# A change to a kernel

A Trainium2 kernel in raw Bass. Each change is traced through the code before it is run; then its result is given, and at the end why.

## The inputs

From the reference program:

~~~python
D_MODEL = 1024
BATCH = 1
SEQ = 512
DEPTH = 1
HEAD_DIM = 64
A_HEADS = 8
A_WIDTH = A_HEADS * HEAD_DIM
DECAY_LORA = 64
ICLR_LORA = 64
GATE_LORA = 160
GN_EPS = 64e-5
B_HEADS = 8
B_WIDTH = B_HEADS * HEAD_DIM
MOBA_BLOCK = 256
MOBA_TOP_K = 3
MOBA_Q_CHUNK = 16
FFN_HIDDEN = ((8 * D_MODEL // 3 + 255) // 256) * 256
RMS_EPS = 1e-6
SHIFT_WIDTH = 3 * A_WIDTH + DECAY_LORA + ICLR_LORA + GATE_LORA
PROJ_WIDTH = SHIFT_WIDTH + 3 * B_WIDTH + 2 * D_MODEL
kernel_name = "hybrid_rwkv7_moba_gated_block"
_drawn_inputs = setup_inputs
def setup_inputs(seed: int = 0) -> dict:
    key = jax.random.key(seed)
    ks = jax.random.split(key, 22)
    L = DEPTH
    f32 = jnp.float32
    def nrm(k, shape, scale):
        return jax.random.normal(k, shape, f32) * scale
    return {
        "x": nrm(ks[0], (BATCH, SEQ, D_MODEL), 1.0),
        "norm_mix_g": 1.0 + nrm(ks[1], (L, D_MODEL), 0.02),
        "w_in": nrm(ks[2], (L, D_MODEL, PROJ_WIDTH), D_MODEL ** -0.5),
        "mu_shift": jax.random.uniform(ks[3], (L, SHIFT_WIDTH), f32),
        "w0": jax.random.uniform(ks[4], (L, A_WIDTH), f32, -6.0, 0.0),
        "w_decay_up": nrm(ks[5], (L, DECAY_LORA, A_WIDTH), 0.5 * DECAY_LORA ** -0.5),
        "a0": nrm(ks[6], (L, A_WIDTH), 0.5),
        "w_iclr_up": nrm(ks[7], (L, ICLR_LORA, A_WIDTH), ICLR_LORA ** -0.5),
        "w_gate_up": nrm(ks[8], (L, GATE_LORA, A_WIDTH), GATE_LORA ** -0.5),
        "k_k": 0.85 + nrm(ks[9], (L, A_WIDTH), 0.05),
        "k_a": 1.0 + nrm(ks[10], (L, A_WIDTH), 0.05),
        "r_k": nrm(ks[11], (L, A_HEADS, HEAD_DIM), 0.1),
        "ln_x_w": 1.0 + nrm(ks[12], (L, A_WIDTH), 0.02),
        "ln_x_b": nrm(ks[13], (L, A_WIDTH), 0.02),
        "w_up_a": nrm(ks[14], (L, A_WIDTH, D_MODEL), A_WIDTH ** -0.5),
        "w_up_b": nrm(ks[15], (L, B_WIDTH, D_MODEL), B_WIDTH ** -0.5),
        "w_o": nrm(ks[16], (L, D_MODEL, D_MODEL), D_MODEL ** -0.5),
        "norm_ffn_g": 1.0 + nrm(ks[17], (L, D_MODEL), 0.02),
        "w_ffn_in": nrm(ks[18], (L, D_MODEL, 2 * FFN_HIDDEN), D_MODEL ** -0.5),
        "w_ffn_out": nrm(ks[19], (L, FFN_HIDDEN, D_MODEL), FFN_HIDDEN ** -0.5),
        "norm_final_g": 1.0 + nrm(ks[20], (D_MODEL,), 0.02),
    }
def setup_inputs(seed=0):
    import zlib
    import numpy as np
    out = dict(_drawn_inputs(seed))
    spreads = {}
    factors = {'norm_mix_g': 3.801,
     'w_decay_up': 7.212,
     'k_k': 27.079,
     'k_a': 3.041,
     'ln_x_w': 61.998,
     'ln_x_b': 59.278,
     'norm_ffn_g': 11.659,
     'norm_final_g': 8.763}
    for name, (base, spread) in spreads.items():
        noise = np.random.default_rng([zlib.crc32(name.encode()), seed]).standard_normal(out[name].shape)
        drawn = base * np.exp(spread * noise) if base else spread * noise
        out[name] = __import__('jax').numpy.asarray(drawn.astype(out[name].dtype))
    for name, factor in factors.items():
        out[name] = (out[name] * factor).astype(out[name].dtype)
    return out
~~~

## The kernel

This version passes the check below. Parts that the changes do not touch are left out, as marked.

~~~python
from contextlib import ExitStack
import concourse.bass as bass
from concourse import mybir
F32 = mybir.dt.float32
F32R = mybir.dt.float32r
U32 = mybir.dt.uint32
ALU = mybir.AluOpType
ACT = mybir.ActivationFunctionType
AX = mybir.AxisListType
P = 128
D = 1024
T = 512
KD = D // P
TT = T // P
HD = 64
AW = 512
NP_ = AW // P
NH = AW // HD
GL = 160
GH = GL // 2
# ... lines 21 to 28 left out
C_WD, C_GD = 1536, 1664
C_Q = 1824
# ... lines 31 to 38 stand in the diff
U_WO = 51
# ... lines 40 to 45 stand in the diff
_at = 0
for _n, _k in (("mu", 12), ("mu_wa", 1), ("mu_g", 2), ("w0", 4), ("a0", 4), ("k_k", 4), ("k_a", 4),
               ("r_k", 4), ("ln_w", 4), ("ln_b", 4), ("g_mix", 8), ("g_ffn", 8)):
    PC[_n] = (_at, _k)
    _at += _k
NPAR = _at
def build(nc, x, norm_mix_g, w_in, mu_shift, w0, w_decay_up, a0, w_iclr_up, w_gate_up, k_k, k_a, r_k,
# ... lines 53 to 55 left out
    w_in, w_up_a, w_up_b, w_o = w_in[0], w_up_a[0], w_up_b[0], w_o[0]
    w_ffn_in, w_ffn_out = w_ffn_in[0], w_ffn_out[0]
    with ExitStack() as ctx:
        at = [(nc.sbuf_base + 31) // 32 * 32]
        top = [0]
        def sb(name, shape, dt=F32):
            t = nc.alloc_sbuf_tensor_at(name, shape, dt, offset=at[0])
            n = 4
            for s in shape[1:]:
                n *= s
            at[0] += (n + 31) // 32 * 32
            top[0] = max(top[0], at[0])
            assert at[0] <= nc.sbuf_usable_end, (name, at[0])
            return t
        def sem(name):
            return ctx.enter_context(nc.semaphore(name))
        PS = ctx.enter_context(nc.psum_tensor("PS", [P, 8, 512], F32))
        ident = sb("ident", [P, P])
        blk1 = sb("blk1", [P, P])
        par = sb("par", [P, NPAR])
        omka = sb("omka", [P, 4])
        hT_hi = sb("hT_hi", [P, KD, T], F32R)
        hT_lo = sb("hT_lo", [P, KD, T], F32R)
        wraw = sb("wraw", [P, NRAW, 1024])
        w_hi = sb("w_hi", [P, NSPL, 1024], F32R)
        w_lo = sb("w_lo", [P, NSPL, 1024], F32R)
        ss = sb("ss", [P, 3, TT])
        rstd = sb("rstd", [P, 3, TT])
        base = at[0]
# ... lines 85 to 90 stand in the diff
        prow = sb("prow", [P, P])
        tmpi = sb("tmpi", [P, P])
        at[0] = mixers
        rkvT = sb("rkvT", [P, 12, T])
        wupda = sb("wupda", [P, AW])
        wupg = sb("wupg", [GH, 2, AW])
        loraT = sb("loraT", [P, T])
        gdT = sb("gdT", [GH, 2, T])
        m_st = sb("m_st", [P, P])
        m_si = sb("m_si", [P, 2, P])
# ... lines 101 to 111 stand in the diff
        V_tok = sb("V_tok", [P, AW])
        B_tok = sb("B_tok", [P, AW])
# ... lines 114 to 146 left out
        at[0] = mixers
# ... lines 148 to 150 left out
        V_b = sb("V_b", [P, TT, AW])
# ... lines 152 to 163 left out
        at[0] = mixed
# ... lines 165 to 169 left out
        at[0] = base
# ... lines 171 to 176 left out
        at[0] = base
        xn2 = sb("xn2", [P, TT, D])
        junk2 = sb("junk2", [P, D])
        at[0] = base
# ... lines 181 to 185 left out
        w_loaded = [sem(f"w_loaded{i}") for i in range(NRAW)]
        w_hi_ready = sem("w_hi_ready")
        w_lo_ready = sem("w_lo_ready")
        w_used = sem("w_used")
# ... lines 190 to 204 left out
        hlo_ready = sem("hlo_ready")
        raw_ready = sem("raw_ready")
        rawd_ready = sem("rawd_ready")
        mixed_ready = sem("mixed_ready")
        lora_ready = sem("lora_ready")
        zeros_ready = sem("zeros_ready")
# ... lines 211 to 214 left out
        nrm2_ready = sem("nrm2_ready")
# ... lines 216 to 219 left out
        sg_ready = sem("sg_ready")
        a_ready = sem("a_ready")
# ... lines 222 to 246 left out
        bonv_ready = sem("bonv_ready")
        gate_mm = sem("gate_mm")
        gate_ready = sem("gate_ready")
# ... lines 250 to 257 left out
        yT_ready = sem("yT_ready")
# ... lines 259 to 261 left out
        vb_ready = sem("vb_ready")
# ... lines 263 to 286 left out
        prod_ready = sem("prod_ready")
# ... lines 288 to 295 left out
        def pc(name, i=0, n=None):
            o, k = PC[name]
            return par[:, o + i:o + i + (k if n is None else n)]
        def wide(col, n=P):
            return col.unsqueeze(2).to_broadcast([P, col.shape[1], n])
        def first(t, b):
# ... lines 302 to 307 stand in the diff
        @block.sync
        def _(sp):
            def start_unit(u, fourth):
                slot = fourth % NRAW
                if not isinstance(u, int) or u >= NRAW:
                    sp.wait_ge(w_lo_ready, u - NRAW + 1)
                return slot
            def load_cols(u, fourth, w, c0, n=P, k0=0):
                slot = start_unit(u, fourth)
                dst = wraw[:, slot, 0:8 * n].rearrange("p (k c) -> p k c", k=8)
                src = w.rearrange("(k p) c -> p k c", p=P)
                for h in range(2):
                    sp.dma_start(dst[:, 4 * h:4 * h + 4, :], src[:, 4 * h:4 * h + 4, bass.ds(c0, n)])\
                      .then_inc(w_loaded[slot], 16)
            def load_rows(u, fourth, w, r0):
                slot = start_unit(u, fourth)
                for h in range(2):
                    sp.dma_start(wraw[:, slot, 512 * h:512 * h + 512],
# ... lines 326 to 343 stand in the diff
                for h in range(2):
                    sp.dma_start(wraw[:, slot, 512 * h:512 * h + 512],
                                 w_in[(2 * j + h) * P:(2 * j + h + 1) * P, C_VB:C_VB + AW])\
                      .then_inc(w_loaded[slot], 16)
            sp.wait_ge(yalo_ready, TT)
            for t in range(TT):
                sp.dma_start(x2[:, t, :], xd[:, t, :]).then_inc(x_again, 16)
            for p in range(NP_):
                load_cols(U_QK + 2 * p, U_QK + 2 * p, w_in, C_Q + P * p)
                load_cols(U_QK + 2 * p + 1, U_QK + 2 * p + 1, w_in, C_KB + P * p)
            with sp.Fori(1, 3) as i1:
                for m in range(4):
                    u = U_GU - 12 + 12 * i1 + 3 * m
                    f = U_GU + 3 * m
                    load_cols(u, f, w_in, C_GA - 4 * P + (4 * i1 + m) * P)
                    load_cols(u + 1, f + 1, w_in, C_GB - 4 * P + (4 * i1 + m) * P)
                    slot = start_unit(u + 2, f + 2)
                    dst = wraw[:, slot, :].rearrange("p (k c) -> p k c", k=8)
# ... lines 362 to 378 left out
            sp.wait_ge(w_used, N_UNITS)
            sp.dma_start(gfin[:], norm_final_g.partition_broadcast(P)).then_inc(gfin_loaded, 16)
            for t in range(TT):
                sp.wait_ge(fin_ready, t + 1)
                sp.dma_start(outd[:, t, :], fin[:, t % 2, :]).then_inc(out_done[t % 2], 16)
            for i in range(2):
                sp.wait_ge(out_done[i], 16 * TT // 2)
        @block.gpsimd
        def _(pool):
# ... lines 388 to 394 left out
            rows = ((mu_shift[0, 0:1536], "mu", P), (mu_shift[0, C_WD:C_WD + P], "mu_wa", P),
                    (mu_shift[0, C_GD:C_GD + GL], "mu_g", GH), (w0[0], "w0", P), (a0[0], "a0", P),
                    (k_k[0], "k_k", P), (k_a[0], "k_a", P), (r_k[0].rearrange("h d -> (h d)"), "r_k", P),
                    (ln_x_w[0], "ln_w", P), (ln_x_b[0], "ln_b", P), (norm_mix_g[0], "g_mix", P),
                    (norm_ffn_g[0], "g_ffn", P))
            for src, name, wdt in rows:
                o, k = PC[name]
                pool.dma_start(prow[o:o + k, 0:wdt], src.rearrange("(r c) -> r c", c=wdt)).then_inc(par_loaded, 16)
            link(pool.memset(tmpi[:], 1.0))
            link(pool.affine_select(out=ident[:], in_=tmpi[:], compare_op=ALU.is_equal, fill=0.0, base=0,
                                    pattern=[[-1, P]], channel_multiplier=1))
            link(pool.memset(blk1[:], 0.0))
# ... lines 407 to 415 stand in the diff
            link(pool.memset(m_si[:], 1.0))
            for i in range(2):
                link(pool.affine_select(out=m_si[:, i, :], in_=m_si[:, i, :], compare_op=ALU.is_ge, fill=0.0,
                                        base=i - 1, pattern=[[1, P]], channel_multiplier=-1))
# ... lines 420 to 422 left out
            for li, b in enumerate([1] + LEVELS[:-1]):
# ... lines 424 to 426 left out
                link(pool.affine_select(out=f, in_=f, compare_op=ALU.is_ge, fill=0.0, base=-b,
                                        pattern=[[-2 * b, nq], [0, b]], channel_multiplier=1))
                link(pool.affine_select(out=f, in_=f, compare_op=ALU.is_ge, fill=0.0, base=2 * b - 1,
                                        pattern=[[2 * b, nq], [0, b]], channel_multiplier=-1))
                link(pool.memset(v[:, :, 1, :], 0.0))
                link(pool.affine_select(out=lmask[:, li, :], in_=lmask[:, li, :], compare_op=ALU.not_equal, fill=1.0,
                                        base=0, pattern=[[-1, P]], channel_multiplier=1))
            for fill, base_ in ((-1.0, 0), (1.0, -1)):
                if fill < 0:
# ... lines 436 to 443 stand in the diff
            pool.memset(MT_rb[:, :, 1, :], 0.0)
            pool.memset(LK_rk[:], 0.0).then_inc(zeros_ready, 1)
            def keys(c):
# ... lines 447 to 452 stand in the diff
                par_ = c % 2
                cs = slice(c * P, (c + 1) * P)
                r_c, k_c = rkvT[:, 0:4, cs], rkvT[:, 4:8, cs]
                pool.wait_ge(a_ready, c + 1)
                link(pool.tensor_tensor(kp[:], aT[:], wide(pc("k_a")), ALU.mult))
# ... lines 458 to 460 left out
                link(pool.tensor_tensor(X[:], X[:], wide(x63[:]), ALU.subtract))
                pool.tensor_tensor(sg[:], X[:], sg[:], ALU.subtract).then_inc(P_ready, 1)
# ... lines 463 to 469 left out
                pool.tensor_tensor(Bt[:], Bt[:], En[:], ALU.mult)
# ... lines 471 to 476 stand in the diff
                    pool.wait_ge(bonus_mm, c)
# ... lines 478 to 484 left out
                pool.tensor_tensor(rk[:], rk[:], wide(pc("r_k")), ALU.mult).then_inc(rk_ready, 1)
# ... lines 486 to 503 left out
            def after_y3(c):
                pool.wait_ge(yT_ready, c + 1)
                pool.wait_ge(bonv_ready, c + 1)
                link(pool.tensor_tensor(yT[:], yT[:], bonv[:], ALU.add))
                pool.wait_ge(gate_ready, c + 1)
# ... lines 509 to 528 left out
            link(pool.affine_select(out=dist[:], in_=sc[:, 0, :], compare_op=ALU.is_ge, fill=BIG, base=T - P,
                                    pattern=[[-1, T]], channel_multiplier=1))
# ... lines 531 to 536 left out
            with pool.Fori(0, KD // 2) as i:
# ... lines 538 to 542 left out
        def _(act):
            def split_hi(u, fourth):
                s = fourth % NRAW
                act.wait_ge(w_loaded[s], (u - fourth % NRAW) // NRAW * 32 + 32 if isinstance(u, int)
                            else (u - s) * (32 // NRAW) + 32)
                if not isinstance(u, int) or u >= NSPL:
                    act.wait_ge(w_used, u - NSPL + 1)
                act.activation(w_hi[:, fourth % NSPL, :], wraw[:, s, :], ACT.Copy).then_inc(w_hi_ready, 1)
            def squares(src, junk_, which, t, ready):
                act.wait_ge(*ready)
                if which or t:
                    act.wait_ge(ss_ready, which * TT + t)
                act.activation(junk_[:], src[:, t, :], ACT.Square, accum_out=ss[:, which, t:t + 1])\
                   .then_inc(ss_ready, 1)
            def std(k):
                act.wait_ge(ms_ready, k + 1)
                act.activation(rstd[:, k // TT, k % TT:k % TT + 1], ss[:, k // TT, k % TT:k % TT + 1], ACT.Sqrt)\
# ... lines 560 to 564 left out
            split_hi(0, 0)
            split_hi(1, 1)
            def h_hi(which, name):
                for k in range(KD):
                    act.wait_ge(xT_ready, which * KD + k + 1)
                    if which == 0 and k == 0:
                        act.wait_ge(par_ready, 1)
# ... lines 572 to 597 stand in the diff
                    ins = act.activation(sg[:, p, :], cols(2, "p (a b) -> p a b", b=P)[:, p, :], ACT.Sigmoid,
                                         bias=pc("w0", p, 1))
                ins.then_inc(sg_ready, 1)
                act.wait_ge(za_mm, c + 1)
                if c:
                    act.wait_ge(B_K_ready, c)
                for p in range(NP_):
                    ins = act.activation(aT[:, p, :], cols(3, "p (a b) -> p a b", b=P)[:, p, :], ACT.Sigmoid,
                                         bias=pc("a0", p, 1))
                ins.then_inc(a_ready, 1)
            def exps(c):
                act.wait_ge(X_ready, c + 1)
                if c > 1:
                    act.wait_ge(gg_ready, c - 1)
                act.activation(gmid[:], x63[:], ACT.Exp, scale=-CDEC).then_inc(gmid_ready, 1)
                act.wait_ge(P_ready, c + 1)
                if c:
                    act.wait_ge(kkE_R_ready, c)
                    act.wait_ge(rk_ready, c)
                act.activation(Ep[:], X[:], ACT.Exp, scale=-CDEC)
                act.activation(En[:], X[:], ACT.Exp, scale=CDEC)
                act.activation(Ee[:], sg[:], ACT.Exp, scale=-CDEC).then_inc(E_ready, 1)
            def norms(c):
                act.wait_ge(nrm2_ready, c + 1)
                act.activation(rinv[:], rinv[:], ACT.Sqrt).then_inc(nrm_ready, 1)
            def tokens(c):
                for i, (dst, bank) in enumerate(((V_tok, 2), (B_tok, 3), (K_tok, 0))):
# ... lines 625 to 628 left out
                    act.activation(dst[:], PS[:, bank, :], ACT.Copy).then_inc(tok_ready, 1)
            def merge(c, li, half):
# ... lines 631 to 635 left out
                if li < 5:
                    act.activation(first(Tm[:, hs, :], b), z[:, 0], ACT.Copy)
                    act.activation(second(TmT[:, hs, :], b), z[:, 1], ACT.Copy).then_inc(T_ready, 1)
                else:
                    act.activation(TmT[0:HD, hs, HD:P], PS[0:HD, 6 + half, 0:256].rearrange("p (h d) -> p h d", d=HD),
                                   ACT.Copy).then_inc(T_ready, 1)
            def minus_u(c):
                for half in range(2):
# ... lines 644 to 647 left out
                    act.activation(U_sb[:, 4 * half:4 * half + 4, :],
                                   PS[:, 6 + half, 0:256].rearrange("p (h d) -> p h d", d=HD), ACT.Copy,
                                   scale=-1.0).then_inc(U_ready, 1)
            def gate_out(c):
# ... lines 652 to 654 left out
                act.activation(gsb[:].rearrange("p a b -> p (a b)"), PS[:, 3, :], ACT.Copy).then_inc(gate_ready, 1)
# ... lines 656 to 658 left out
            def y_affine(c):
# ... lines 660 to 662 left out
                for p in range(NP_):
                    ins = act.activation(yT[:, p, :], cols(1, "p (a b) -> p a b", b=P)[:, p, :], ACT.Identity,
                                         bias=pc("ln_b", p, 1), scale=pc("ln_w", p, 1))
                ins.then_inc(yT_ready, 1)
# ... lines 667 to 675 stand in the diff
                if c:
# ... lines 677 to 679 left out
                if more:
                    sigmoids(c + 1)
                merge(c, 1, 0)
                merge(c, 1, 1)
                if more:
                    norms(c + 1)
# ... lines 686 to 691 left out
                if more:
                    exps(c + 1)
                for li in range(4, 6):
                    merge(c, li, 0)
                    merge(c, li, 1)
# ... lines 697 to 710 stand in the diff
                    split_hi(u + 2, u + 2)
                    act.wait_ge(w_used, u + 1)
                    if p >= 2:
                        act.wait_ge(s_done, 8 * (p - 1))
                    act.activation(dst[:, p % 2, :], PS[:, i, :], ACT.Copy, scale=scale).then_inc(qk_ready, 1)
# ... lines 716 to 730 left out
            def ob_hi(p):
                act.wait_ge(obf_ready, p + 1)
                act.activation(obT_hi[:, p, :], obf[:], ACT.Copy).then_inc(obhi_ready, 1)
# ... lines 734 to 746 left out
            with act.Fori(0, 2) as i:
                for m in range(4):
# ... lines 749 to 751 left out
                    for g in range(2):
                        split_hi(u + 2 + g, f + 2 + g)
                        act.wait_ge(w_used, u + g + 1)
# ... lines 755 to 766 left out
            with act.Fori(0, FT // 2) as i:
                for j in range(2):
# ... lines 769 to 771 left out
                    act.wait_ge(w_used, u + 1)
                    act.activation(sgf[:, j, :], PS[:, 2 * j, :], ACT.Sigmoid).then_inc(sgf_ready, 1)
                    split_hi(u + 3, f + 3)
                    act.wait_ge(prod_ready, 2 * i + j + 3)
                    act.activation(act_hi[:, bass.ds(2 * i + j, 1), :], prod[:, j:j + 1, :], ACT.Copy)\
                       .then_inc(acthi_ready, 1)
            with act.Fori(0, (FT - 2) // 4) as i:
                for j in range(4):
                    split_hi(U_FO + 2 + 4 * i + j, U_FO + 2 + j)
            act.wait_ge(w_used, N_UNITS)
            for m in range(1, KD, 2):
                act.activation(zT[:, m, :], PS[:, m, :], ACT.Copy).then_inc(zT_ready, 1)
# ... lines 784 to 787 left out
        def _(dve):
# ... lines 789 to 792 left out
                dve.wait_ge(dve_order, n[0])
            def split_lo(u, fourth):
                s, q = fourth % NRAW, fourth % NSPL
                dve.wait_ge(w_hi_ready, u + 1)
                dve.tensor_tensor(w_lo[:, q, :], wraw[:, s, :], w_hi[:, q, :].bitcast(F32), ALU.subtract)\
                   .then_inc(w_lo_ready, 1)
            def mean_square(which, t):
                k = which * TT + t
                dve.wait_ge(ss_ready, k + 1)
                s = ss[:, which, t:t + 1]
                dve.tensor_scalar(s, s, 1.0 / D, RMS_EPS, ALU.mult, ALU.add).then_inc(ms_ready, 1)
            def norm(src, dst, which, t):
# ... lines 805 to 809 left out
                if dst is not None:
                    dve.tensor_scalar(dst[:, t, :], src[:, t, :], r, None, ALU.mult).then_inc(xn_ready, 1)
            def h_lo(which, name):
                for k in range(KD):
                    dve.wait_ge(hhi_ready, which * KD + k + 1)
                    dve.scalar_tensor_tensor(out=hT_lo[:, k, :], in0=PS[:, k, :], scalar=pc(name, k, 1),
                                             in1=hT_hi[:, k, :].bitcast(F32), op0=ALU.mult, op1=ALU.subtract)\
                       .then_inc(hlo_ready, 1)
            dve.wait_ge(par_T, 1)
            dve.tensor_copy(par[:], PS[:, 7, 0:NPAR]).then_inc(par_ready, 1)
            dve.wait_ge(par_ready, 1)
            dve.tensor_scalar(omka[:], pc("k_a"), -1.0, 1.0, ALU.mult, ALU.add).then_inc(omka_ready, 1)
            for t in range(TT):
# ... lines 823 to 853 stand in the diff
                   .then_inc(nrm2_ready, 1)
            def key_norm2(c):
                dve.wait_ge(nrm_ready, c + 1)
                dve.reciprocal(rinv[:], rinv[:]).then_inc(rinv_ready, 1)
            def decay_sums(c):
                dve.wait_ge(sg_ready, c + 1)
                if c:
                    dve.wait_ge(E_ready, c)
                link(dve.tensor_tensor_scan(X[:].rearrange("p a b -> p (a b)"), resets[:],
                                            sg[:].rearrange("p a b -> p (a b)"), 0.0, ALU.mult, ALU.add))
                if c:
                    dve.wait_ge(gmid_ready, c)
                dve.tensor_copy(x63[:], X[:, :, HD - 1]).then_inc(X_ready, 1)
            def scores(c):
                for q in range(10):
# ... lines 869 to 872 left out
                    if q < 2:
                        dst = M_ts[:, 4 * odd:4 * odd + 4, :]
                        mask = m_st[:].unsqueeze(1).to_broadcast([P, 4, P])
                        src = cols(q % 4, "p (h t) -> p h t", h=4)
                    else:
                        h = 4 * odd + 2 * ((q - 2) % 4 // 2)
                        dst = (MT_rb if q < 6 else LK_rk)[:, h:h + 2]
                        mask = m_si[:].unsqueeze(1).to_broadcast([P, 2, 2, P])
                        src = cols(q % 4, "p (h k t) -> p h k t", h=2, k=2)
                    dve.copy_predicated(out=dst, mask=mask.bitcast(U32), data=src).then_inc(score_ready, 1)
# ... lines 883 to 908 left out
            def bonus(c):
# ... lines 910 to 912 left out
                dve.tensor_tensor(bonv[:], cols(2, "p (a b) -> p a b", b=P), rkvT[:, 8:12, c * P:(c + 1) * P],
                                  ALU.mult).then_inc(bonv_ready, 1)
# ... lines 915 to 942 left out
            def ya_lo(c):
                cs = slice(c * P, (c + 1) * P)
# ... lines 945 to 954 stand in the diff
                first_merge(c)
# ... lines 956 to 959 left out
                if more:
                    key_norm(c + 1)
                    decay_sums(c + 1)
                merge(c, 2, 0)
                merge(c, 2, 1)
                if more:
                    key_norm2(c + 1)
# ... lines 967 to 976 left out
                    state(c)
# ... lines 978 to 985 stand in the diff
                    u = U_QK + 2 * p + i
                    split_lo(u + 2, u + 2)
            def score_bias(h, t):
# ... lines 989 to 994 left out
                dve.tensor_tensor_reduce(sc[:, k % 2, 0:w], PS[:, 2 + k % 2, 0:w], alibi[:, h % 2, T - w:T],
# ... lines 996 to 1029 left out
            dve.memset(ss[:, 0, 0:1], 0.0).then_inc(gmul_ready, 2)
            with dve.Fori(0, 2) as i:
                for m in range(4):
# ... lines 1033 to 1036 left out
                    for g in range(3):
                        split_lo(u + 2 + g, f + 2 + g)
                    dve.wait_ge(sgate_ready, 2 * k + 2)
                    dve.wait_ge(w_used, u + 3)
# ... lines 1041 to 1043 left out
                    dve.tensor_tensor(mixT_lo[:, bass.ds(k, 1), :], msum[:, m % 2:m % 2 + 1, :],
                                      mixT_hi[:, bass.ds(k, 1), :].bitcast(F32), ALU.subtract)\
# ... lines 1046 to 1051 stand in the diff
                dve.tensor_tensor(x2[:, t, :].rearrange("p (a b) -> p a b", a=2),
                                  x2[:, t, :].rearrange("p (a b) -> p a b", a=2), PS[:, 2 * t:2 * t + 2, :],
                                  ALU.add).then_inc(x2_ready, 1)
            for t in range(TT):
# ... lines 1056 to 1062 stand in the diff
                    f = U_FI + 2 * j
                    k = 2 * i + j
                    split_lo(u + 2, f + 2)
                    dve.wait_ge(sgf_ready, k + 1)
                    dve.tensor_tensor(gact[:, j, :], sgf[:, j, :], PS[:, 2 * j, :], ALU.mult).then_inc(gact_ready, 1)
                    split_lo(u + 3, f + 3)
                    dve.wait_ge(gact_ready, k + 1)
                    dve.wait_ge(w_used, u + 2)
                    dve.tensor_tensor(prod[:, j, :], gact[:, j, :], PS[:, 2 * j + 1, :], ALU.mult)\
                       .then_inc(prod_ready, 1)
                    dve.wait_ge(acthi_ready, k + 1)
                    dve.tensor_tensor(act_lo[:, bass.ds(k, 1), :], prod[:, j:j + 1, :],
                                      act_hi[:, bass.ds(k, 1), :].bitcast(F32), ALU.subtract)\
                       .then_inc(actlo_ready, 1)
            with dve.Fori(0, (FT - 2) // 4) as i:
                for j in range(4):
                    split_lo(U_FO + 2 + 4 * i + j, U_FO + 2 + j)
            dve.wait_ge(w_used, N_UNITS)
# ... lines 1081 to 1096 left out
        def _(pe):
            def three(out_, a_hi, a_lo, b_hi, b_lo, start, stop):
                pe.matmul(out_, a_hi, b_hi, start=start, stop=False)
                pe.matmul(out_, a_hi, b_lo, start=False, stop=False)
                return pe.matmul(out_, a_lo, b_hi, start=False, stop=stop)
            def project(u, fourth, bank, width=P, act_=(hT_hi, hT_lo), k0=0, nk=KD, fresh=None):
                q = fourth % NSPL
                for k in range(nk):
                    if fresh is not None:
                        pe.wait_ge(hlo_ready, fresh + k + 1)
                    w = slice((k0 + k) * width, (k0 + k + 1) * width)
                    ins = three(PS[0:width, bank, :], w_hi[:, q, w], w_lo[:, q, w], act_[0][:, k, :],
                                act_[1][:, k, :], k == 0, k == nk - 1)
                return ins
            def take(u):
                pe.wait_ge(w_lo_ready, u + 1)
            def transposes(which, src):
                for t in range(TT):
                    pe.wait_ge(xn_ready, which * TT + t + 1)
                    for k in range(KD):
# ... lines 1117 to 1119 left out
            pe.wait_ge(consts, 1)
            pe.wait_ge(par_loaded, 16 * 12)
# ... lines 1122 to 1141 stand in the diff
                    pe.wait_ge(tok_ready, 3 * c)
                else:
                    pe.wait_ge(lora_ready, 2)
                    pe.wait_ge(lora_w_loaded, 48)
                for p in range(NP_):
                    ins = pe.matmul(PS[:, 2, p * P:(p + 1) * P], wupda[0:HD, p * P:(p + 1) * P], loraT[0:HD, cs],
                                    start=True, stop=True)
                ins.then_inc(z_mm, 1)
                for p in range(NP_):
                    ins = pe.matmul(PS[:, 3, p * P:(p + 1) * P], wupda[HD:P, p * P:(p + 1) * P], loraT[HD:P, cs],
                                    start=True, stop=True)
# ... lines 1153 to 1160 stand in the diff
                par_ = c % 2
                pe.wait_ge(B_K_ready, c + 1)
                pe.wait_ge(kkE_R_ready, c + 1)
                def bank_free(q):
                    if q >= 4:
                        pe.wait_ge(score_ready, 10 * c + q - 3)
# ... lines 1167 to 1173 stand in the diff
                    for i in range(4 if q < 2 else 2):
                        for odd in range(2):
# ... lines 1176 to 1232 left out
            def solve(c):
# ... lines 1234 to 1250 left out
                pe.wait_ge(sg_ready, min(c + 2, TT))
                pe.matmul(PS[:, 2, :], blk1[:], rk[:].rearrange("p a b -> p (a b)"), start=True, stop=True)\
                  .then_inc(bonus_mm, 1)
                pe.wait_ge(a_ready, min(c + 2, TT))
# ... lines 1255 to 1267 left out
            def state(c):
                pe.wait_ge(U_ready, 2 * c + 2)
                if c + 1 < TT:
                    pe.wait_ge(nrm2_ready, c + 2)
# ... lines 1272 to 1278 left out
            def outputs(c):
                par_ = c % 2
                if c:
                    pe.wait_ge(yT_ready, c)
# ... lines 1283 to 1294 left out
            def y_T(c):
                pe.wait_ge(yn_ready, c + 1)
                if c + 1 < TT:
                    pe.wait_ge(score_ready, 10 * (c + 1) + 10)
                for p in range(NP_):
# ... lines 1300 to 1307 stand in the diff
                scores(c)
                tokens(c)
                if c:
                    y_T(c - 1)
                for li in range(6):
# ... lines 1313 to 1316 left out
                    if more and li == 0:
                        lora(c + 1)
                    if more and li == 1:
                        key_norm(c + 1)
# ... lines 1321 to 1331 stand in the diff
                for kk_ in range(2):
                    k = 2 * j + kk_
# ... lines 1334 to 1340 stand in the diff
                for i in range(2):
                    u = U_QK + 2 * p + i
# ... lines 1343 to 1350 stand in the diff
                r = slice(HD * (h % 2), HD * (h % 2) + HD)
                if t == 0:
                    pe.wait_ge(qk_ready, 2 * (h // 2) + 2)
                if k >= 2:
# ... lines 1355 to 1360 stand in the diff
                t = k % TT
# ... lines 1362 to 1367 left out
            def values(k):
# ... lines 1369 to 1372 left out
                for j in range(t + 1):
                    ins = pe.matmul(PS[:, 6, t * HD:(t + 1) * HD], PT[:, k % 2, j, :],
                                    V_b[:, j, h * HD:(h + 1) * HD], start=j == 0, stop=j == t)
# ... lines 1376 to 1400 left out
            with pe.Fori(0, 2) as i:
                for m in range(4):
# ... lines 1403 to 1406 left out
                    for g in range(2):
# ... lines 1408 to 1410 left out
                        project(u + g, f + g, b + g).then_inc(w_used, 1)
# ... lines 1412 to 1414 left out
                    ins.then_inc(w_used, 1)
            def by_rows(u, fourth, k, start, stop):
                q = fourth % NSPL
                take(u)
                for t in range(TT):
                    ts = slice(t * P, (t + 1) * P)
# ... lines 1421 to 1424 left out
                ins.then_inc(w_used, 1)
            pe.wait_ge(mixlo_ready, KD)
# ... lines 1427 to 1430 left out
            with pe.Fori(0, FT // 2) as i:
                for j in range(2):
                    k = 2 * i + j
                    for g in range(2):
# ... lines 1435 to 1437 left out
                        if g == 0:
                            pe.wait_ge(prod_ready, k + 1)
                        project(u, f, 2 * j + g, fresh=KD if j == g == 0 else None).then_inc(w_used, 1)
            def down(u, fourth, k, start, stop):
# ... lines 1442 to 1448 left out
                ins.then_inc(w_used, 1)
# ... lines 1450 to 1455 left out
            pe.wait_ge(zT_ready, KD)
# ... lines 1457 to 1478 left out
~~~

## The check

Each version is built for the chip and then run in the instruction-level simulator with its race detector on. The run must end, and the outputs must be finite and agree with the reference within bounds. A version can fail by a data race, a semaphore race, a deadlock, NaN or inf, wrong values, a read of memory that it has not written, or a refusal by the build. The simulator fills memory that was never written with NaN and refuses most reads of bytes that still belong to an earlier tile. The race detector takes semaphore waits and drains, with what follows from them, as order. Queue order serves between TensorE's matmuls and transposes, except in the row-tile case below; on another engine it does not order a compute instruction's write after an earlier compute instruction's read, whatever the distance. It also counts as data races, when nothing orders them, two engines on one PSUM bank and 32-partition quadrant, reads included; two matmuls from different row tiles of one tiling mode into one bank and quadrant; and two Pool instructions in which different Q7 cores both read or both write the same 16 partitions, the cores being counted from each operand's start partition. A wait on an engine's compute instruction covers its earlier compute instructions. Most reads of SBUF or PSUM bytes last written under another tensor's name are refused, padding included.

## Change 1, to the kernel above

~~~diff
--- before.py
+++ after.py
@@ -31,8 +31,8 @@
 C_KB, C_VB = C_Q + 512, C_Q + 1024
 C_GA = C_Q + 1536
 C_GB = C_GA + D
-U_RKV = 0
-U_LORA = 12
+U_LORA = 0
+U_RKV = 3
 U_VB = 15
 U_QK = 19
 U_GU = 27
@@ -40,6 +40,9 @@
 U_FI = 59
 U_FO = 103
 N_UNITS = U_FO + FT
+N_SHIFT = 15
+RKV_TILE = [4, 5, 6, 7, 0, 1, 2, 3, 8, 9, 10, 11]
+VB_BANK = [2, 5, 6, 7]
 NRAW = 4
 NSPL = 2
 PC = {}
@@ -85,6 +88,12 @@
         yaT_hi = sb("yaT_hi", [P, NP_, T], F32R)
         yaT_lo = sb("yaT_lo", [P, NP_, T], F32R)
         mixers = at[0]
+        at[0] = base
+        raw = sb("raw", [P, 2, 516])
+        rawd = sb("rawd", [P, 2, 512])
+        lmix = sb("lmix", [P, 3, 512])
+        assert at[0] <= mixers
+        at[0] = mixers
         xt = sb("xt", [P, TT, D])
         xn = sb("xn", [P, TT, D])
         junk = sb("junk", [P, D])
@@ -101,11 +110,6 @@
         lmask = sb("lmask", [P, 6, P])
         umask = sb("umask", [P, HD])
         resets = sb("resets", [P, 4 * P])
-        chunk0 = at[0]
-        raw = sb("raw", [P, 2, 516])
-        rawd = sb("rawd", [P, 2, 512])
-        lmix = sb("lmix", [P, 3, 512])
-        at[0] = chunk0
         kkE_R = sb("kkE_R", [P, 2, NP_, 2, P])
         Bt = sb("Bt", [P, NP_, P])
         Kt = sb("Kt", [P, NP_, P])
@@ -302,6 +306,8 @@
             return t.rearrange("p h (q two r) -> p h q two r", two=2, r=b)[:, :, :, 0, :]
         def second(t, b):
             return t.rearrange("p h (q two r) -> p h q two r", two=2, r=b)[:, :, :, 1, :]
+        def shift_bank(u):
+            return 4 + u % 2 if u else 0
         def cols(bank, shape, **k):
             return PS[:, bank, :].rearrange(shape, **k)
         block = ctx.enter_context(nc.Block())
@@ -326,18 +332,16 @@
                                  w[bass.ds(r0, P), 512 * h:512 * h + 512]).then_inc(w_loaded[slot], 16)
             for t in range(TT):
                 sp.dma_start(xt[:, t, :], xd[:, t, :]).then_inc(x_loaded[t], 16)
-            for j in range(NRAW):
-                load_cols(U_RKV + j, U_RKV + j, w_in, P * j)
+            load_cols(U_LORA, U_LORA, w_in, C_WD)
+            for h in range(2):
+                load_cols(U_LORA + 1 + h, U_LORA + 1 + h, w_in, C_GD + GH * h, n=GH)
+            load_cols(U_RKV, U_RKV, w_in, RKV_TILE[0] * P)
             sp.wait_ge(xT_ready, KD)
             sp.dma_start(wupda[0:HD, :], w_decay_up[0]).then_inc(lora_w_loaded, 16)
             sp.dma_start(wupda[HD:P, :], w_iclr_up[0]).then_inc(lora_w_loaded, 16)
             sp.dma_start(wupg[:], w_gate_up[0].rearrange("(h p) c -> p h c", p=GH)).then_inc(lora_w_loaded, 16)
-            with sp.Fori(1, 3) as i:
-                for j in range(4):
-                    load_cols(U_RKV + 4 * i + j, j, w_in, (4 * i + j) * P)
-            load_cols(U_LORA, U_LORA, w_in, C_WD)
-            for h in range(2):
-                load_cols(U_LORA + 1 + h, U_LORA + 1 + h, w_in, C_GD + GH * h, n=GH)
+            for j in range(1, 12):
+                load_cols(U_RKV + j, U_RKV + j, w_in, RKV_TILE[j] * P)
             for j in range(4):
                 u = U_VB + j
                 slot = start_unit(u, u)
@@ -407,9 +411,9 @@
             pool.memset(blk1[0:HD, 0:HD], 1.0)
             link(pool.memset(blk1[HD:P, HD:P], 1.0))
             pool.memset(ss[:, 2, :], 0.0).then_inc(consts, 1)
+            pool.memset(raw[:, :, 0:1], 0.0).then_inc(zeros_ready, 1)
             pool.wait_ge(xT_ready, KD)
             pool.wait_ge(par_ready, 1)
-            pool.memset(raw[:, :, 0:1], 0.0).then_inc(zeros_ready, 1)
             link(pool.memset(m_st[:], 1.0))
             link(pool.affine_select(out=m_st[:], in_=m_st[:], compare_op=ALU.is_ge, fill=0.0, base=-1,
                                     pattern=[[-1, P]], channel_multiplier=1))
@@ -436,8 +440,6 @@
                     link(pool.memset(umask[:], 0.0))
                 link(pool.affine_select(out=umask[:], in_=umask[:], compare_op=ALU.not_equal, fill=fill, base=base_,
                                         pattern=[[-2, HD]], channel_multiplier=1))
-            pool.wait_ge(mixed_ready, 15)
-            pool.wait_ge(lora_ready, 2)
             for h in range(NH):
                 pool.tensor_copy(M_ts[:, h, :], ident[:])
                 pool.tensor_copy(MT_rb[:, h, 0, :], ident[:])
@@ -447,6 +449,8 @@
                 kc = rkvT[:, 4:8, c * P:(c + 1) * P]
                 if c:
                     pool.wait_ge(nrm2_mm, c)
+                else:
+                    pool.wait_ge(mixed_ready, U_RKV + 4)
                 link(pool.tensor_tensor(kk[:], kc, wide(pc("k_k")), ALU.mult))
                 pool.tensor_tensor(sq[:], kk[:], kk[:], ALU.mult).then_inc(kkf_sq, 1)
             def factors(c):
@@ -471,6 +475,8 @@
                 pool.tensor_tensor(Kt[:], kp[:], En[:], ALU.mult).then_inc(B_K_ready, 1)
                 if c >= 2:
                     pool.wait_ge(y_mm, c - 1)
+                if c == 0:
+                    pool.wait_ge(mixed_ready, U_RKV + 8)
                 pool.tensor_tensor(kkE_R[:, par_, :, 0, :], kk[:], Ee[:], ALU.mult)
                 pool.tensor_tensor(kkE_R[:, par_, :, 1, :], r_c, Ep[:], ALU.mult).then_inc(kkE_R_ready, 1)
                 if c:
@@ -572,26 +578,16 @@
                     act.activation(hT_hi[:, k, :], PS[:, k, :], ACT.Copy, scale=pc(name, k, 1))\
                        .then_inc(hhi_ready, 1)
             h_hi(0, "g_mix")
-            def raw_tile(u, j):
-                act.wait_ge(w_used, U_RKV + u + 1)
-                if not isinstance(u, int) or u >= 2:
+            def raw_tile(u):
+                act.wait_ge(w_used, u + 1)
+                if u >= 2:
                     act.wait_ge(mixed_ready, u - 1)
-                act.activation(raw[:, j, 1:T + 1], PS[:, j, :], ACT.Copy).then_inc(raw_ready, 1)
-            act.wait_ge(zeros_ready, 1)
-            for j in range(4):
-                split_hi(j + 2, j + 2)
-                raw_tile(j, j % 2)
-            with act.Fori(1, 3) as i:
-                for j in range(4):
-                    split_hi(4 * i + j + 2, j + 2)
-                    raw_tile(4 * i + j, j % 2)
-            for j in range(12, 15):
-                split_hi(j + 2, j + 2)
-                raw_tile(j, j % 2)
-            act.wait_ge(mixed_ready, 15)
-            act.activation(loraT[0:HD, :], lmix[0:HD, 0, :], ACT.Tanh)
-            act.activation(loraT[HD:P, :], lmix[HD:P, 0, :], ACT.Copy).then_inc(lora_ready, 1)
-            act.activation(gdT[:], lmix[0:GH, 1:3, :], ACT.Sigmoid).then_inc(lora_ready, 1)
+                act.activation(raw[:, u % 2, 1:T + 1], PS[:, shift_bank(u), :], ACT.Copy).then_inc(raw_ready, 1)
+            def lora_inputs():
+                act.wait_ge(mixed_ready, U_LORA + 3)
+                act.activation(loraT[0:HD, :], lmix[0:HD, 0, :], ACT.Tanh)
+                act.activation(loraT[HD:P, :], lmix[HD:P, 0, :], ACT.Copy).then_inc(lora_ready, 1)
+                act.activation(gdT[:], lmix[0:GH, 1:3, :], ACT.Sigmoid).then_inc(lora_ready, 1)
             def sigmoids(c):
                 act.wait_ge(z_mm, c + 1)
                 for p in range(NP_):
@@ -667,9 +663,17 @@
             def ya_hi(c):
                 act.wait_ge(ya_ready, c + 1)
                 act.activation(yaT_hi[:, :, c * P:(c + 1) * P], yT[:], ACT.Copy).then_inc(yahi_ready, 1)
-            sigmoids(0)
-            norms(0)
-            exps(0)
+            for u in range(N_SHIFT):
+                split_hi(u + 2, u + 2)
+                raw_tile(u)
+                if u == 3:
+                    lora_inputs()
+                if u == 5:
+                    sigmoids(0)
+                if u == 9:
+                    norms(0)
+                if u == 11:
+                    exps(0)
             for c in range(TT):
                 more = c + 1 < TT
                 tokens(c)
@@ -697,14 +701,16 @@
                 gate_out(c)
                 minus_u(c)
                 ystd(c)
+            split_hi(U_VB + 2, U_VB + 2)
             y_affine(TT - 1)
+            split_hi(U_VB + 3, U_VB + 3)
             ya_hi(TT - 1)
+            for j in range(2, 4):
+                split_hi(U_VB + j + 2, U_VB + j + 2)
             act.wait_ge(yalo_ready, TT)
-            for j in range(4):
-                split_hi(U_VB + j + 2, U_VB + j + 2)
             act.wait_ge(w_used, U_VB + 4)
             for t in range(TT):
-                act.activation(V_b[:, t, :], PS[:, t, :], ACT.Copy).then_inc(vb_ready, 1)
+                act.activation(V_b[:, t, :], PS[:, VB_BANK[t], :], ACT.Copy).then_inc(vb_ready, 1)
             def q_k(p):
                 for i, (dst, scale) in enumerate(((qT, -HD ** -0.5), (kT, 1.0))):
                     u = U_QK + 2 * p + i
@@ -823,31 +829,25 @@
                 mean_square(0, t)
             for t in range(TT):
                 norm(xt, xn, 0, t)
-            h_lo(0, "g_mix")
             split_lo(0, 0)
             split_lo(1, 1)
-            def shift(u, j, dst, mu, np_=P):
+            h_lo(0, "g_mix")
+            def shift(u):
+                np_, j = P, u % 2
+                if u == U_LORA:
+                    dst, mu = lmix[:, 0, :], pc("mu_wa")
+                elif u < U_RKV:
+                    np_ = GH
+                    dst, mu = lmix[0:GH, u, :], par[0:GH, PC["mu_g"][0] + u - 1:PC["mu_g"][0] + u]
+                else:
+                    tile = RKV_TILE[u - U_RKV]
+                    dst, mu = rkvT[:, tile, :], pc("mu", tile, 1)
                 dve.wait_ge(raw_ready, u + 1)
                 dve.tensor_tensor(rawd[0:np_, j, :], raw[0:np_, j, 0:T], raw[0:np_, j, 1:T + 1], ALU.subtract)\
                    .then_inc(rawd_ready, 1)
                 dve.wait_ge(rawd_ready, u + 1)
                 dve.scalar_tensor_tensor(out=dst, in0=rawd[0:np_, j, :], scalar=mu, in1=raw[0:np_, j, 1:T + 1],
                                          op0=ALU.mult, op1=ALU.add).then_inc(mixed_ready, 1)
-            for j in range(4):
-                split_lo(j + 2, j + 2)
-                shift(j, j % 2, rkvT[:, j, :], pc("mu", j, 1))
-            with dve.Fori(1, 3) as i:
-                for j in range(4):
-                    split_lo(4 * i + j + 2, j + 2)
-                    shift(4 * i + j, j % 2, rkvT[:, bass.ds(4 * i + j, 1), :].rearrange("p a b -> p (a b)"),
-                          par[:, bass.ds(4 * i + j, 1)])
-            for j in range(12, 15):
-                split_lo(j + 2, j + 2)
-                if j == 12:
-                    shift(j, j % 2, lmix[:, 0, :], pc("mu_wa"))
-                else:
-                    shift(j, j % 2, lmix[0:GH, j - 12, :], par[0:GH, PC["mu_g"][0] + j - 13:PC["mu_g"][0] + j - 12],
-                          GH)
             def key_norm(c):
                 dve.wait_ge(nrm2_mm, c + 1)
                 dve.tensor_scalar(rinv[:], cols(0, "p (a b) -> p a b", b=P), 1e-24, None, ALU.max)\
@@ -945,10 +945,15 @@
                 dve.wait_ge(yahi_ready, c + 1)
                 dve.tensor_tensor(yaT_lo[:, :, cs], yT[:], yaT_hi[:, :, cs].bitcast(F32), ALU.subtract)\
                    .then_inc(yalo_ready, 1)
-            dve.wait_ge(lora_ready, 2)
-            key_norm(0)
-            key_norm2(0)
-            decay_sums(0)
+            for u in range(N_SHIFT):
+                split_lo(u + 2, u + 2)
+                shift(u)
+                if u == 6:
+                    decay_sums(0)
+                if u == 9:
+                    key_norm(0)
+                if u == 10:
+                    key_norm2(0)
             for c in range(TT):
                 more = c + 1 < TT
                 scores(c)
@@ -978,8 +983,10 @@
                 y_centre(c)
                 y_var(c)
                 y_rstd(c)
+            split_lo(U_VB + 2, U_VB + 2)
+            split_lo(U_VB + 3, U_VB + 3)
             ya_lo(TT - 1)
-            for j in range(4):
+            for j in range(2, 4):
                 split_lo(U_VB + j + 2, U_VB + j + 2)
             def q_k_split(p):
                 for i in range(2):
@@ -1046,6 +1053,7 @@
                        .then_inc(mixlo_ready, 1)
             for k in range(KD):
                 split_lo(U_WO + k + 2, U_WO + k + 2)
+            dve.memset(ss[:, 0, 0:1], 0.0).then_inc(prod_ready, 2)
             dve.wait_ge(x_again, 16 * TT)
             dve.wait_ge(w_used, U_WO + KD)
             for t in range(TT):
@@ -1056,7 +1064,6 @@
                 mean_square(1, t)
                 norm(x2, xn2, 1, t)
             h_lo(1, "g_ffn")
-            dve.memset(ss[:, 0, 0:1], 0.0).then_inc(prod_ready, 2)
             with dve.Fori(0, FT // 2) as i:
                 for j in range(2):
                     u = U_FI + 4 * i + 2 * j
@@ -1122,20 +1129,6 @@
             pe.transpose(PS[:, 7, 0:NPAR], prow[0:NPAR, :], ident[0:NPAR, 0:NPAR]).then_inc(par_T, 1)
             pe.wait_ge(par_ready, 1)
             transposes(0, xn)
-            def shift_tile(u, fourth, width=P):
-                take(u)
-                if not isinstance(u, int) or u >= 2:
-                    pe.wait_ge(raw_ready, u - 1)
-                project(u, fourth, fourth % 2, width, fresh=0 if fourth == 0 and isinstance(u, int) else None)\
-                    .then_inc(w_used, 1)
-            for j in range(4):
-                shift_tile(j, j)
-            with pe.Fori(1, 3) as i:
-                for j in range(4):
-                    shift_tile(4 * i + j, j)
-            shift_tile(12, 12)
-            shift_tile(13, 13, GH)
-            shift_tile(14, 14, GH)
             def lora(c):
                 cs = slice(c * P, (c + 1) * P)
                 if c:
@@ -1153,8 +1146,6 @@
                 ins.then_inc(za_mm, 1)
             def key_norm(c):
                 pe.wait_ge(kkf_sq, c + 1)
-                if c == 0:
-                    pe.wait_ge(raw_ready, 15)
                 pe.matmul(PS[:, 0, :], blk1[:], sq[:].rearrange("p a b -> p (a b)"), start=True, stop=True)\
                   .then_inc(nrm2_mm, 1)
             def scores(c):
@@ -1167,7 +1158,7 @@
                     elif c:
                         pe.wait_ge(*((S_ready, c), (yc_ready, c), (bonv_ready, c), (gate_ready, c))[q])
                     else:
-                        pe.wait_ge(*((nrm2_ready, 1), (raw_ready, 15), (sg_ready, 1), (a_ready, 1))[q])
+                        pe.wait_ge(*((nrm2_ready, 1), (hlo_ready, KD), (sg_ready, 1), (a_ready, 1))[q])
                 for q in range(0, 10, 2):
                     bank_free(q)
                     bank_free(q + 1)
@@ -1300,8 +1291,18 @@
                     ins = pe.transpose(PS[:, 1, p * P:(p + 1) * P],
                                        yT[:, p, :], ident[:])
                 ins.then_inc(yT_mm, 1)
-            lora(0)
-            key_norm(0)
+            for u in range(N_SHIFT):
+                take(u)
+                if u >= 3:
+                    pe.wait_ge(raw_ready, u - 1)
+                project(u, u, shift_bank(u), GH if u in (U_LORA + 1, U_LORA + 2) else P, fresh=0 if u == 0 else None)\
+                    .then_inc(w_used, 1)
+                if u == 4:
+                    lora(0)
+                if u == 8:
+                    key_norm(0)
+            pe.wait_ge(raw_ready, N_SHIFT)
+            pe.wait_ge(mixed_ready, N_SHIFT)
             pe.wait_ge(zeros_ready, 2)
             for c in range(TT):
                 more = c + 1 < TT
@@ -1321,11 +1322,10 @@
                 solve(c)
                 state(c) if more else None
                 outputs(c)
-            y_T(TT - 1)
             pe.wait_ge(bonv_ready, TT)
-            pe.wait_ge(gate_ready, TT)
-            pe.wait_ge(yT_ready, TT)
             for j in range(4):
+                if j == 1:
+                    y_T(TT - 1)
                 u = U_VB + j
                 q = u % NSPL
                 take(u)
@@ -1334,7 +1334,7 @@
                     w = slice(512 * kk_, 512 * kk_ + 512)
                     for t in range(TT):
                         ts = slice(t * P, (t + 1) * P)
-                        ins = three(PS[:, t, :], hT_hi[:, k, ts], hT_lo[:, k, ts], w_hi[:, q, w], w_lo[:, q, w],
+                        ins = three(PS[:, VB_BANK[t], :], hT_hi[:, k, ts], hT_lo[:, k, ts], w_hi[:, q, w], w_lo[:, q, w],
                                     k == 0, k == KD - 1)
                 ins.then_inc(w_used, 1)
             def q_k(p):
@@ -1343,8 +1343,8 @@
                     take(u)
                     if p:
                         pe.wait_ge(qk_ready, 2 * (p - 1) + i + 1)
-                    else:
-                        pe.wait_ge(vb_ready, i + 1)
+                    elif i:
+                        pe.wait_ge(yT_ready, TT)
                     project(u, u, i).then_inc(w_used, 1)
             def attn_scores(k):
                 h, t = k // TT, k % TT
@@ -1355,6 +1355,7 @@
                     pe.wait_ge(sc_ready, k - 1)
                 else:
                     pe.wait_ge(vb_ready, TT)
+                    pe.wait_ge(gate_ready, TT)
                 pe.matmul(PS[:, 2 + k % 2, 0:P * (t + 1)], qT[r, (h // 2) % 2, t * P:(t + 1) * P],
                           kT[r, (h // 2) % 2, 0:P * (t + 1)], start=True, stop=True).then_inc(s_done, 1)
             def probs_T(k):
~~~

### Trace

1. The diff in order.
- Units: `U_LORA = 0`, `U_RKV = 3`; new `N_SHIFT`, `RKV_TILE`, `VB_BANK`.
- SBUF: `raw`, `rawd`, `lmix` move from `chunk0` to `base`, over `yaT_hi`/`yaT_lo`.
- `shift_bank(u)` gives bank 0 for u=0, else 4 or 5.
- SP: the lora columns load first, into `wraw` slots 0, 1, 2; k tile 4 goes into slot 3.
- Pool: the memset of `raw[:, :, 0:1]` moves ahead of the `xT_ready` wait; the bulk `mixed_ready`/`lora_ready` waits go, with narrower ones in `keys` and `factors`.
- ACT: `raw_tile` is rewritten, `act.wait_ge(zeros_ready, 1)` is removed, and `lora_inputs`, `sigmoids(0)`, `norms(0)`, `exps(0)` enter the unit loop. V splits and evacuation banks change.
- DVE: splits 0 and 1 go before `h_lo`; `shift(u)` is unrolled; chunk 0 work is interleaved; the `prod_ready` memset moves.
- PE: projections interleave with `lora(0)` and `key_norm(0)`; V projections use banks 2, 5, 6, 7; `y_T` and several waits move.

2. Space of the moved buffers. `yaT_hi` and `yaT_lo` take 4*512*4 = 8192 bytes each, 16384 in all. `raw` takes 2*516*4 = 4128, `rawd` 4096, `lmix` 6144: 14368 together. The new assertion holds. `xt` and `xn` begin at `mixers`, so the early memset of `raw` does not touch them. Before `yaT_hi` is written in chunk 0, `ya_hi` waits `ya_ready`, whose Pool chain waits `bonv_ready` from DVE, after every `shift`. That aliasing closes.

3. Is every byte of the first weight slots written before it is read? SP runs `load_cols(U_LORA + 1 + h, U_LORA + 1 + h, w_in, C_GD + GH * h, n=GH)`, so u = 1 and 2 use slots 1 and 2. With n = GH = 80, `dst = wraw[:, slot, 0:8 * n]` is columns 0 to 639. Columns 640 to 1023 are not part of either DMA.

4. The reader is `act.activation(w_hi[:, fourth % NSPL, :], wraw[:, s, :], ACT.Copy)`, which takes all 1024 columns whatever the unit's width. For `split_hi(1, 1)` the slot is 1 and the wait is `w_loaded[1]` at (1-1)//4*32+32 = 32, which the two half loads of unit 1 meet. The read then covers columns 640 to 1023 of slot 1.

5. Did those columns have a writer before? In the old order the gate units were 13 and 14, in slots 1 and 2. Units 1, 5, 9 and 2, 6, 10, each 1024 columns wide, had filled the slots; tails were stale but finite, under the same name `wraw`. In the new order the next load of slot 1 is unit 5, whose `start_unit` waits `w_lo_ready` >= 2. That increment comes from `split_lo(1, 1)`, after `split_hi(1, 1)`. So no later load can fill the tail first.

6. Could something else fill it? `wraw` is allocated once and no printed memset names it. Lines 388 to 394 of Pool are left out, but the old kernel had no need of one there. On the printed lines 384 columns of slot 1, on 128 partitions, are read without ever having been written, and hold the simulator's NaN fill. `split_lo` would read the same tail. The matmul of width 80 uses only `w` slices up to 640, so the NaN need not reach an output; the read itself is still made. Unit 2 in slot 2 repeats it.

7. The zero column. `shift(0)` on DVE reads `raw[0:np_, j, 0:T]`, including column 0, written by `pool.memset(raw[:, :, 0:1], 0.0).then_inc(zeros_ready, 1)`. ACT writes only columns 1 to T. The removed `act.wait_ge(zeros_ready, 1)` had carried the order. What remains is PE's wait on `consts`, but that increment belongs to the memset of `ss`, issued before the memset of `raw`, and does not cover it. PE's `zeros_ready` wait at 2 comes after all 15 units. An unseen wait in the ACT or PE prologue cannot supply it: in the old kernel that memset and all later Pool work came after `xT_ready`, on which the prologue itself bears. Hence DVE's read at u=0 has no order after the Pool write: a second fault, a data race, at a later point of the run than `split_hi(1, 1)`.

8. Shift banks. Unit 0 is in bank 0, with `fresh=0` waiting `hlo_ready` for each k. Units 1 and 2 go to banks 5 and 4 after all eight of those waits, so `h_lo` is done there. Unit 3 returns to bank 5 after `raw_ready` 2, unit 4 to bank 4 after `raw_ready` 3. These close. `lora(0)` writes banks 2 and 3 and `key_norm(0)` bank 0, whose reader `raw_tile(0)` finished by `raw_ready` 1.

9. Cycle among the interleaved waits? DVE's `decay_sums(0)` after u=6 needs `sg_ready` from ACT after u=5, which needs `z_mm` from PE after u=4, which needs `lora_ready` from ACT after u=3, which needs `mixed_ready` 3. Pool's `keys(0)` waits `mixed_ready` 7, met by units 3 to 6, the four k tiles; `kkf_sq` then lets PE pass u=8. ACT's `exps(0)` after u=11 waits on `P_ready`, from Pool with `X_ready` and `a_ready`. No loop back into later units appears.

10. r tiles are units 7 to 10, so `mixed_ready` 11 before `r_c` is used is the right count. PE waits `mixed_ready` 15 before the chunk loop, which covers the v tiles.

11. V and tail. `VB_BANK` moves values off banks 0 and 1, and `attn_scores` gains `gate_ready` TT. The moved memset adds 2 to `prod_ready` on the same engine before its other increments. Nothing here precedes the finding of step 6.

12. Ranking. Step 6 is met first, at the second weight split, on every schedule: a full-width read of a slot only 640 columns of which were ever loaded. The race of step 7 comes later. The forecast is a refused read of never-written memory; since the fill is NaN, it could also be reported as NaN on the way.

Verdict before the run: it reads memory that it has not written, or goes out of bounds (chance of passing: 3 in 100).

### Result

The version read memory that it had not written, or went out of bounds.

~~~text
RuntimeError: Attempt to read data for sbuf tensor wraw_55 (id: 12) accessed memory that's partially uninitialized
~~~

## Trying a fix

Step 6 found this read: units 1 and 2 load 640 of the 1024 columns that `split_hi` and `split_lo` take from `wraw`, which the message names. Both splits must stop at 640. Step 7's missing `zeros_ready` wait is restored, and DVE gets one before `decay_sums(0)`.

~~~diff
--- before.py
+++ after.py
@@ -309,4 +309,6 @@
         def shift_bank(u):
             return 4 + u % 2 if u else 0
+        def split_cols(u):
+            return 8 * GH if isinstance(u, int) and u in (U_LORA + 1, U_LORA + 2) else 1024
         def cols(bank, shape, **k):
             return PS[:, bank, :].rearrange(shape, **k)
@@ -554,5 +556,6 @@
                 if not isinstance(u, int) or u >= NSPL:
                     act.wait_ge(w_used, u - NSPL + 1)
-                act.activation(w_hi[:, fourth % NSPL, :], wraw[:, s, :], ACT.Copy).then_inc(w_hi_ready, 1)
+                n = split_cols(u)
+                act.activation(w_hi[:, fourth % NSPL, 0:n], wraw[:, s, 0:n], ACT.Copy).then_inc(w_hi_ready, 1)
             def squares(src, junk_, which, t, ready):
                 act.wait_ge(*ready)
@@ -664,4 +667,5 @@
                 act.wait_ge(ya_ready, c + 1)
                 act.activation(yaT_hi[:, :, c * P:(c + 1) * P], yT[:], ACT.Copy).then_inc(yahi_ready, 1)
+            act.wait_ge(zeros_ready, 1)
             for u in range(N_SHIFT):
                 split_hi(u + 2, u + 2)
@@ -801,5 +805,6 @@
                 s, q = fourth % NRAW, fourth % NSPL
                 dve.wait_ge(w_hi_ready, u + 1)
-                dve.tensor_tensor(w_lo[:, q, :], wraw[:, s, :], w_hi[:, q, :].bitcast(F32), ALU.subtract)\
+                m = split_cols(u)
+                dve.tensor_tensor(w_lo[:, q, 0:m], wraw[:, s, 0:m], w_hi[:, q, 0:m].bitcast(F32), ALU.subtract)\
                    .then_inc(w_lo_ready, 1)
             def mean_square(which, t):
@@ -950,4 +955,5 @@
                 shift(u)
                 if u == 6:
+                    dve.wait_ge(zeros_ready, 2)
                     decay_sums(0)
                 if u == 9:
~~~

The width-80 matmuls use only the 640 columns that remain. ACT's wait at 1 orders the zero column before `shift(0)` through `raw_ready`. DVE's wait at 2 orders `resets`, likely written by Pool in left-out lines, before `decay_sums(0)`, now ahead of `key_norm(0)`. Pool reaches 2 after only `xT_ready` and `par_ready`, so no cycle appears. The main risk is a hidden fault in left-out waits of the tail or chunk 0. Chance of passing: 77 in 100.

The patched version passed the check.

The run confirms that both splits can stop at column 640 and that neither `zeros_ready` wait deadlocks; the patched version was not run on a chip. The patch cures the read and gives up none of the new order. Neither wait was tested alone. The one at 2 rests on the guess that Pool writes `resets` in left-out lines; that Pool reaches 2 after only `xT_ready` and `par_ready` rests on such lines too.

## Why change 1 failed

The deciding rule is the check's: a version can fail by a read of memory that it has not written, even where no output uses the bytes. Before the change the same load and split lines stood, but the gate units were 13 and 14, and units 1, 5, 9 and 2, 6, 10 had already filled slots 1 and 2 whole.

A chip would not be harmed by this fault: by the code, the stale tail is split and never multiplied, and units 3 and 4 rewrite the two `w_hi` slots whole. Only the checker objects.

The trace in hindsight. The forecast was right. Steps 3 to 6 decided it. Step 6 rested on Pool lines left out; the result settles it, since no unseen writer filled the tail. Step 7 ruled out an unseen wait by an argument from the old kernel's order, which the result does not test. No run reached the race of step 7 on `raw[:, :, 0:1]`; the patched version orders that access with `act.wait_ge(zeros_ready, 1)` before ACT's unit loop, from where `raw_ready` carries the order to DVE. The trace did not ask who orders the `resets` read in `decay_sums(0)`, which used to follow `key_norm(0)` and now precedes it. The patched version waits `zeros_ready` 2 there, though the writer of `resets` is not printed.

To carry over. When a change reorders loads into shared buffer slots, check each narrow load that now comes first in its slot against the full-width reader, since earlier wide loads may have been what filled the tail.
